# A change to a kernel

A Trainium2 kernel in raw Bass. Each change is traced through the code before it is run; then its result is given, and at the end why.

## The inputs

From the reference program:

~~~python
D_MODEL = 1024
BATCH = 1
SEQ = 512
DEPTH = 2
CONV_WIDTH = 512
CONV_KSIZE = 3
ATTN_HEADS = 8
HEAD_DIM = 64
ATTN_WIDTH = ATTN_HEADS * HEAD_DIM
IDX_HEADS = 8
IDX_DIM = 64
INDEX_TOPK = 256
Q_BLOCK = 128
ROPE_THETA = 10000.0
POOL_WINDOWS = (2, 4, 8, 16)
POOL_GROUPS = 4
POOL_WIDTH = 512
POOL_GROUP_DIM = POOL_WIDTH // POOL_GROUPS
N_BRANCHES = 3
RMS_EPS = 1e-6
IN_SPLITS = (CONV_WIDTH, CONV_WIDTH, CONV_WIDTH, CONV_WIDTH,
             ATTN_WIDTH, ATTN_WIDTH, ATTN_WIDTH, ATTN_WIDTH,
             IDX_HEADS * IDX_DIM, IDX_DIM, IDX_HEADS,
             POOL_WIDTH, POOL_WIDTH,
             N_BRANCHES * D_MODEL)
IN_WIDTH = 4 * CONV_WIDTH + 4 * ATTN_WIDTH + IDX_HEADS * IDX_DIM + IDX_DIM + IDX_HEADS + 2 * POOL_WIDTH + N_BRANCHES * D_MODEL
GRID_W = 64
ATT_Q_HEADS = 8
ATT_KV_HEADS = 2
ATT_Q_W = ATT_Q_HEADS * HEAD_DIM
ATT_KV_W = ATT_KV_HEADS * HEAD_DIM
HY_WIDTH = 512
HY_ORDER = 2
HY_BANDS = 16
HY_EMB = 1 + 2 * HY_BANDS
HY_FFN = 64
def setup_inputs(seed=0):
    out = dict(first_inputs(seed))
    for name, value in second_inputs(seed + 1).items():
        if name != "x":
            out[name + "_2"] = value
    return out
def setup_inputs(seed=0):
    import zlib
    import numpy as np
    out = dict(_drawn_inputs(seed))
    spreads = {}
    factors = {'q_norm_g': 4.753,
     'k_norm_g': 5.339,
     'ln_mix_2': 3.471,
     'attn_qnorm_2': 8.0,
     'attn_knorm_2': 8.0,
     'hy_b1_2': 8.0,
     'hy_b2_2': 6.286,
     'hy_b3_2': 5.17,
     'hy_freq_2': 8.0,
     'gla_b_lr_2': 3.3,
     'gla_onorm_2': 7.817,
     'ln_x_2': 8.0,
     'ln_mem_2': 8.0,
     'x_qnorm_2': 8.0,
     'x_knorm_2': 8.0,
     'ln_mlp_2': 5.617}
    for name, (base, spread) in spreads.items():
        noise = np.random.default_rng([zlib.crc32(name.encode()), seed]).standard_normal(out[name].shape)
        drawn = base * np.exp(spread * noise) if base else spread * noise
        out[name] = __import__('jax').numpy.asarray(drawn.astype(out[name].dtype))
    for name, factor in factors.items():
        out[name] = (out[name] * factor).astype(out[name].dtype)
    return out
~~~

## The kernel

This version passes the check below. Parts that the changes do not touch are left out, as marked.

~~~python
import numpy as np
import concourse.bass as bass
from concourse import mybir
from contextlib import ExitStack
SEQ = 512
DM = 1024
EPS = 1e-6
NEG = -1e30
GONE = -3e38
BIG = 3e38
MAGIC = 12582912.0
NRAW = 3
ARENA = 65
NSP = 3
PB_COLS = 220
NORMS = ["ng0", "ng1", "lnmix0", "lnx0", "lnp0", "lnmix1", "lnx1", "lnp1"]
fp32 = mybir.dt.float32
fp32r = mybir.dt.float32r
ALU = mybir.AluOpType
ACT = mybir.ActivationFunctionType
AX = mybir.AxisListType
class Signal:
    def __init__(self, sem):
        self.sem, self.n, self.at = sem, 0, {}
    def up(self, *tags):
        self.n += 1
        for t in tags:
            self.at[t] = (self.sem, self.n)
        return self.sem, 1
class Landing:
    def __init__(self, sems):
        self.sems, self.n, self.at = sems, 0, {}
    def up(self, tag):
        i = self.n % len(self.sems)
        self.at[tag] = (self.sems[i], 16 * (self.n // len(self.sems) + 1))
        self.n += 1
        return self.sems[i], 16
    def turn(self):
        return self.sems[self.n % len(self.sems)], 16 * (self.n // len(self.sems))
class Waits:
    def __init__(self, e):
        self.e, self.seen = e, {}
    def wait_ge(self, sig, tag):
        if tag in sig.at:
            self.value(*sig.at[tag])
        else:
            sig.at[tag] = (None, 0)
    def value(self, sem, v):
        if sem is not None and v > self.seen.get(id(sem), 0):
            self.seen[id(sem)] = v
            self.e.wait_ge(sem, v)
class Count:
    def op(self, *a, **k):
        return self
# ... lines 55 to 58 left out
    def __init__(self, kind, *a, src=None, w=(), pj=False, s=False, t=False, o=False):
        self.kind, self.a, self.src, self.w = kind, a, src, list(w)
        self.pj, self.s, self.t, self.o = pj, s, t, o
        self.w0 = None
# ... lines 63 to 76 left out
def needs(u):
# ... lines 78 to 92 left out
    if k == "k" and a[0] == "b":
        return [(("ysplit", a[1], 1, 1), 4.0)]
    if k == "gate" and a[0] == "b" and a[2] == 1:
        return [(("ysplit", a[1], 1, 1), 4.0)]
    if k in ("qss", "kss"):
        return [((k[0], *a), 2.8)]
# ... lines 99 to 141 left out
        return [(("gstate", l, hp, 1), 4.0), (("ginside", l, hp, hh), 5.2), (("gy", l, hp, 0) if hh else ("gy", l, hp - 1, 1), 1.6)]
    if k == "gss":
        return [(("gout", *a), 1.2)]
    if k == "gy":
        return [(("gss", *a), 2.4), (("go", *a), 1.8)]
    if k == "mnorm":
        return [(("msq", a[0]), 5.0)]
    if k == "msplit":
        return [(("mnorm", a[0]), 2.8 + 1.6 * a[1])]
    if k == "xkss":
        return [(("xk", *a, 1), 1.8)]
    if k == "xk":
        return [(("msplit", a[0], 3), 2.6)]
    if k == "xq":
        return [(("xsc", a[0], a[1] - 2), 0.0)]
    if k == "xqss":
        return [(("xq", *a, 1), 2.8)]
    if k == "xsc":
        l, hd = a
        return [(("xqss", l, hd), 0.5), (("xsc", l, hd - 1), 6.0)]
    if k == "xnrm":
        return [(("xsc", *a), 5.0)]
    if k == "xtr":
        return [(("xnrm", *a), 2.0)]
    if k == "xpv":
        return [(("xtr", a[0], a[1]), 1.4)]
    if k == "fm1":
        return [(("fm0", *a), 5.0)]
    if k == "fm2":
        return [(("fm1", *a), 10.0)]
    if k in ("tokv", "tokx"):
        l, i = a
        return [(("hy", l, 0 if k == "tokv" else 1, 3), 4.4), ((k, l, i - 2), 1.0)]
    if k == "usplit":
        l, o, i = a
        return [(("inv", l, 0, i), 1.2) if o else (("tokv", l, i), 1.4)]
    if k == "filt":
        l, o, tq, d = a
        return [(("filt", l, o, tq, 0), 0.0) if d else (("fsplit", l, o, tq - 1), 3.0)] + ([(("filt0", l, 1), 4.0)] if o else [])
    if k == "fsplit":
        return [(("filt", *a, 1), 2.6)] + ([(("fspec", a[0], 0, 1), 0.0)] if a[1] else [])
    if k == "fsum":
        return [(("fsplit", *a, 3), 6.0)]
    if k == "fspec":
        l, o, j2 = a
        return [(("fsum", l, o), 1.6)] + ([(("tokx", l, 3), 0.5)] if o else [])
    if k == "uspec":
        l, o, j2 = a
        return [(("usplit", l, o, 3), 2.5)] + ([] if o else [(("fspec", l, 1, 1), 5.0)])
    if k == "ysplit":
        return [(("uspec", *a), 9.0)]
    if k == "hxr":
        return [(("tokx", *a, 3), 1.5), (("fsum", *a, 0), 6.0)]
    if k == "inv":
        return [(("ysplit", a[0], a[1], 1), 6.0)]
    if k == "x2ld":
        return [(("ysplit", a[0], 0, 1), 5.0)]
    if k == "hyout":
        return [(("inv", a[0], 1, 3), 2.2), (("x2ld", a[0]), 3.0)]
    if k == "vturn":
        return [(("vs", a[0]), 1.2)]
    if k == "msq":
        return [(("mld", a[0]), 3.0)]
    if k == "split" and a[0] == "YX":
        return [(("xpv", a[1], a[2] // 2, a[2] % 2), 0.6)]
    return []
def merged(*lists):
    lists = [list(s) for s in lists]
    left = {(u.kind, *u.a) for s in lists for u in s}
    out, ended, t = [], {}, 0.0
    while any(lists):
        heads = []
        for s in lists:
            if s and all(x not in left for x, us in needs(s[0])):
                start = max([t] + [ended[x] + us for x, us in needs(s[0]) if x in ended])
                slack = 0.7 if pe_time(s[0]) else 4.0
                heads.append((start if start > t + slack else t, len(heads), start, s))
        first, _, start, s = min(heads, key=lambda h: h[:2])
        u = s.pop(0)
        if pe_time(u):
            t = start = start + pe_time(u)
        else:
            t = first
        left.discard((u.kind, *u.a))
        ended[(u.kind, *u.a)] = start
        out.append(u)
    return out
def order_of_work(steps):
    plan = []
    def proj(kind, *a, src, w, n=1):
        return Unit(kind, *a, src=src, w=w, pj=True)
    def after_norm(n, first):
        return [Unit("fac", n), first, Unit("facmm", n, pj=True)]
    def out_product(x, name, l, key, src):
        out = []
        for c in range(8):
            if c == 0:
                out += [Unit("xld", x, 0), Unit("xld", x, 1)]
            if c < 6:
                out.append(Unit("xld", x, c + 2))
            out.append(proj("wo", x, c, src=src, w=[(key, l, name, c)]))
            if c:
                out.append(Unit("nadd", x + 1, c - 1))
        return out + [Unit("nadd", x + 1, 7)]
    def gated(kind, l, n, br, y, first, last):
        out = []
        for c in range(8):
            out.append(proj("gate", kind, l, br, c, src=("H", n), w=[(kind, l, "gate", 8 * br + c)]))
            out.append(proj("by", kind, l, br, c, first, last, src=y, w=[(kind, l, "br", br, c)]))
            if last and c:
                out.append(Unit("split", "M", (kind, l), c - 1))
        if last:
            out.append(Unit("split", "M", (kind, l), 7))
        return out
    def two_gated(l, n):
        a = gated("a", l, n, 0, ("YA", ("a", l)), True, False)
        b = gated("a", l, n, 2, ("YC", ("a", l)), False, False)
        return [u for c in range(8) for u in a[2 * c:2 * c + 2] + b[2 * c:2 * c + 2]]
    def block_one(l):
        n = l
        H = ("H", n)
        A = ("a", l)
# ... lines 264 to 292 left out
        def qk(c):
            return [proj("q", "a", l, c, src=H, w=[(*A, "q", c)]), proj("k", "a", l, c, src=H, w=[(*A, "k", c)]),
                    Unit("qss", "a", l, c, pj=True), Unit("kss", "a", l, c, pj=True),
                    Unit("qrope", "a", l, c), Unit("krope", "a", l, c)]
        main += qk(0)
        for c in range(4):
            nxt = qk(c + 1) if c < 3 else []
            for i in range(4):
                main.append(Unit("sc", "a", l, c, i, s=True))
                main += nxt[:2]
                nxt = nxt[2:]
                if i:
                    main.append(Unit("tr", "a", l, c, i - 1, t=True))
                main.append(Unit("nrm", "a", l, c, i))
            main += nxt
            main.append(proj("agate", l, c, src=H, w=[(*A, "agate", c)]))
            main.append(Unit("tr", "a", l, c, 3, t=True))
            main.append(Unit("pv", "a", l, c, o=True))
            main += [Unit("atty", l, c), Unit("split", "YB", A, c)]
        out = after_norm(n, first) + merged(main, sel, side)
        out += gated("a", l, n, 1, ("YB", A), False, True)
        wo = out_product(l, "wo", l, "a", ("M", A))
        if not l:
            return out + wo
        wo = merged(filter_mlp(0), wo)
        return out + wo[:-8] + [Unit("filt0", 0, 0)] + wo[-8:]
    def filter_mlp(l):
        return [Unit("fm0", l), Unit("fm1", l, pj=True), Unit("fm2", l, pj=True)]
    def mix_second(l):
        x = 2 + 3 * l
        H = ("H", x)
        B = ("b", l)
        def hy(part, c):
            return proj("hy", l, part, c, src=H, w=[(*B, "hy", 4 * part + c)])
        def filt(o):
            return [[Unit("filt", l, o, tq, 0, s=True), Unit("filt", l, o, tq, 1, s=True)] for tq in range(4)]
        f0, f1 = filt(0), filt(1)
        out = f0[0] + after_norm(x, hy(0, 0))
        tokens = [Unit("tokv", l, i, t=i < 3, pj=i == 3) for i in range(4)] + [Unit("usplit", l, 0, i) for i in range(4)]
        tokens += [Unit("tokx", l, i, t=i < 3, pj=i == 3) for i in range(4)] + [Unit("hxr", l)]
        for o in range(2):
            for j2 in range(2):
                tokens.append(Unit("uspec", l, o, j2, w=[("dft", "f", j2, l, o)]))
            tokens += [Unit("ysplit", l, o, 0), Unit("ysplit", l, o, 1)]
            for j in range(4):
                tokens.append(proj("inv", l, o, j, src=("Y", (l, o, j // 2)), w=[("dft", "i", j, l, o)]))
                if o == 0:
                    tokens.append(Unit("usplit", l, 1, j))
            if o == 0:
                tokens.append(Unit("x2ld", l))
        tokens += [Unit("hyout", l, c, t=True) for c in range(4)] + [Unit("split", "YB", B, c) for c in range(4)]
        filters = []
        for o, f in enumerate((f0, f1)):
            for c in range(4):
                filters += (f[c] if o or c else []) + [Unit("fsplit", l, o, c)]
            if o == 0:
                filters.append(Unit("filt0", l, 1))
            filters += [Unit("fsum", l, o, pj=True)] + [Unit("fspec", l, o, j2, w=[("dft", "f", j2, l, o)]) for j2 in range(2)]
        parts = [hy(0, c) for c in range(1, 4)] + [hy(2, c) for c in range(4)] + [hy(1, c) for c in range(4)]
        gates = [proj("park", l, c, src=H, w=[("b", l, "gate", 16 + c)]) for c in range(8)]
        def qc(c):
            return [proj("q", "b", l, c, src=H, w=[(*B, "q", c)]), Unit("qss", "b", l, c, pj=True), Unit("qrope", "b", l, c)]
        head = [proj("k", "b", l, 0, src=H, w=[(*B, "k", 0)]), proj("vs", l, src=H, w=[(*B, "v", 0)]),
                Unit("kss", "b", l, 0, pj=True), Unit("krope", "b", l, 0), Unit("vturn", l, t=True)] + qc(0)
        main = head
        for c in range(4):
            nxt = qc(c + 1) if c < 3 else []
            for i in range(4):
                main.append(Unit("sc", "b", l, c, i, s=True))
                main += nxt[:1]
                nxt = nxt[1:]
                if i:
                    main.append(Unit("tr", "b", l, c, i - 1, t=True))
                main.append(Unit("nrm", "b", l, c, i))
            main += [Unit("tr", "b", l, c, 3, t=True), Unit("pv", "b", l, c, o=True), Unit("bsplit", l, c)]
        out += merged(tokens, filters, parts, main, gates, gated("b", l, x, 1, ("YB", B), True, False))
        main = [Unit("rt", x, pj=True), proj("lr", l, src=H, w=[(*B, "lr", 0)])]
        main += [Unit("gfront", l, 0, d, pj=True) for d in range(2)]
        main += [Unit("gscan", l, 0)]
        main += [Unit("gvtok", l, j, src=H, w=[(*B, "gv", j)], s=(j == 0), t=(j == 0)) for j in range(4)]
        for hp in range(2):
            main += [proj("gk", l, hp, src=H, w=[(*B, "gk", hp)]), proj("gq", l, hp, src=H, w=[(*B, "gq", hp)])]
            main += [Unit("gexp", l, hp, 0), Unit("gexp", l, hp, 1), Unit("gmul", l, hp, 0), Unit("gmul", l, hp, 1)]
            main += [Unit("gturn", l, hp, t=True)]
            main += [Unit("gstate", l, hp, 0, s=True), Unit("ginside", l, hp, 0, t=True), Unit("grun", l, hp, 0)]
            main += [Unit("gstate", l, hp, 1, s=True), Unit("ginside", l, hp, 1, t=True), Unit("grun", l, hp, 1)]
# ... lines 379 to 392 left out
    def memory(l):
        B = ("b", l)
        out = [Unit("mld", l), Unit("msq", l), Unit("mnorm", l, pj=True)] + [Unit("msplit", l, j) for j in range(4)]
        for hd in range(4):
            out += [Unit("xk", l, hd, kk, src=("MN", l), w=[(*B, "xk", 2 * hd + kk)], pj=True) for kk in range(2)]
            out += [Unit("xkss", l, hd, pj=True)]
        for half in range(2):
            out += [Unit("xv", l, half, j, src=("MN", l), w=[(*B, "xv", half, j)], t=(j == 0)) for j in range(4)]
        return out
    def cross(l):
        x = 3 + 3 * l
        H = ("H", x)
        B = ("b", l)
        def xq(hd):
            return [proj("xq", l, hd, kk, src=H, w=[(*B, "xq", 2 * hd + kk)]) for kk in range(2)] + [
                Unit("xqss", l, hd, pj=True)]
# ... lines 409 to 417 left out
    def mlp(l, aux):
        x = 4 + 3 * l
        H = ("H", x)
# ... lines 421 to 465 left out
def program(nc, ins, place, out, steps=8):
    ctx = ExitStack()
    with ctx:
        def fixed(name, shape, dt=fp32):
            return ctx.enter_context(nc.sbuf_tensor(name, shape, dt))
        H = fixed("H", [128, 8, 2, 512], fp32r)
        WRAW = fixed("WRAW", [128, NRAW, 1024])
        WSP = fixed("WSP", [128, NSP, 2, 1024], fp32r)
        RN = fixed("RN", [128, 512])
        ACC = fixed("ACC", [128, 512])
        def at(first, name, n, dt=fp32):
            with nc.sbuf_tensor("below_" + name, [128, max(first, 1), 512], fp32) as pad:
                if first:
                    with nc.sbuf_tensor(name, [128, n, 512], dt) as t:
                        return t
            with nc.sbuf_tensor(name, [128, n, 512], dt) as t:
                return t
        YAC, YBP = at(0, "YAC", 16, fp32r), at(16, "YBP", 8, fp32r)
        MS, COSA, SINA = at(24, "MS", 8), at(32, "COSA", 1), at(33, "SINA", 1)
        BIAS, VA4, QA, KA = at(34, "BIAS", 3), at(37, "VA4", 4), at(41, "QA", 2), at(43, "KA", 2)
        PA, PTA, RXA, GA = at(45, "PA", 4), at(49, "PTA", 8), at(57, "RXA", 4), at(62, "GA", 3)
        HR, HU, HY = at(0, "HR", 16, fp32r), at(16, "HU", 8, fp32r), at(0, "HY", 16, fp32r)
        FM, HV, HX, X2 = at(24, "FM", 8), at(40, "HV", 4), at(44, "HX", 4), at(36, "X2", 4)
        FS = at(32, "FS0", 8), at(24, "FS1", 8)
        SKB, FACC, HYT, W3 = (at(48, "SK0", 1), at(64, "SK1", 1)), at(49, "FACC", 2), at(51, "HYT", 2), at(53, "W3", 2)
        HID, WIN, FT, FP = at(55, "HID", 1), at(56, "WIN", 2), at(58, "FT", 4), at(62, "FP", 2)
        US, TS = (at(53, "US0", 4), at(61, "US1", 4)), at(57, "TS", 4)
        FMT = at(50, "FMT", 5)
        YBC, YAB, MB = at(0, "YBC", 8, fp32r), at(8, "YAB", 8, fp32r), at(24, "MB", 16, fp32r)
        MBG = at(24, "MBG", 16)
        MSB = at(16, "MSB", 8)
        COSB, SINB, KB, VB, QB = at(24, "COSB", 1), at(25, "SINB", 1), at(26, "KB", 2), at(28, "VB", 1), at(29, "QB", 2)
        VF, RXB, PB, PTB, GB = at(35, "VF", 1), at(31, "RXB", 4), at(36, "PB", 4), at(40, "PTB", 8), at(61, "GB", 3)
        WL, LR, RST, GV = at(24, "WL", 1), at(25, "LR", 1), at(26, "RST", 1), at(27, "GV", 4)
        LG, ES, GKQ = at(31, "LG", 4), at(35, "ES", 4), at(39, "GKQ", 2)
        KI, QD, AM, SS = at(41, "KI", 2), at(43, "QD", 2), at(45, "AM", 4), at(49, "SS", 4)
        GS = at(53, "GS", 4)
        MN, MT, KM, VM = at(8, "MN", 8, fp32r), at(57, "MT", 4), at(49, "KM", 4), at(53, "VM", 4)
        MACC, KSQ = at(46, "MACC", 1), at(44, "KSQ", 2)
        YX, XQ, XSQ, XP, XPT = at(8, "YX", 16, fp32r), at(24, "XQ", 4), at(28, "XSQ", 4), at(32, "XP", 8), at(40, "XPT", 4)
        YM, XN, MR = at(0, "YM", 32, fp32r), at(32, "XN", 8), at(40, "MR", 4)
        XLS = {0: PA, 1: PA, 2: at(40, "XLB", 4), 3: at(60, "XLC", 4)}
        SQA, SQB, SQC, SQD = at(49, "SQA", 2), at(62, "SQB", 2), at(44, "SQC", 2), at(47, "SQD", 2)
        fixed("ARENA", [128, ARENA, 512])
        CST = fixed("CST", [128, 6, 128])
        PAR = fixed("PAR", [128, PB_COLS])
        EPSC = fixed("EPSC", [128, 2])
        SM = fixed("SM", [128, 16, 16])
        IW = fixed("IW", [128, 32])
        banks = [ctx.enter_context(nc.psum_tensor(f"B{i}", [128, 512], fp32)) for i in range(8)]
        S0, S1, T0, T1, O = 3, 4, 5, 6, 7
        parked = nc.dram_tensor("parked", [2, 12, 128, 512], fp32, kind="Internal").ap()
        xs = [nc.dram_tensor(f"xs{i}", [8, 128, 512], fp32, kind="Internal").ap() for i in range(2)]
# ... lines 519 to 521 left out
        def sem(name):
            return ctx.enter_context(nc.semaphore(name))
# ... lines 524 to 526 left out
        pool_done = Signal(sem("s_pool_done"))
# ... lines 528 to 535 left out
        NW = len(weights)
        def par(name, i=0, rows=128):
            c = place["par", name] + i
            return PAR[0:rows, c:c + 1]
        def rope_number(ab, what, c):
            if ab == "a":
                return {"ik": 0, "iq": 1 + c, "q": 5 + 2 * c, "k": 6 + 2 * c}[what]
            return 0 if what == "k" else 1 + c
        def rope_tiles(ab, what, c):
            r, X = rope_number(ab, what, c), RXA if ab == "a" else RXB
            return X[:, r % 2, :], X[:, 2 + r % 2, :]
        def turned_tile(ab, what, c):
            if what in ("ik", "k"):
                return KB[:, 0, :] if ab == "b" else KA[:, 1 if what == "ik" else c % 2, :]
            return (QA if ab == "a" else QB)[:, c % 2, :]
        def rope_before(ab, l, what, c, back):
            r = rope_number(ab, what, c) - back
            for k, cs in (("ik", (0,)), ("iq", range(4)), ("q", range(4)), ("k", range(4))):
                for i in cs:
                    if (ab == "a" or k in "qk" and (k == "q" or i == 0)) and rope_number(ab, k, i) == r:
                        return ("rope", ab, l, k, i)
            return None
        def residual(n, c):
            if n == 0:
                return MS[:, c, :], landed, ("xin", c)
            if n in (4, 7, 3, 6) or n in (1, 2):
                tile = {1: PA, 2: PA, 3: XLS[2], 6: XLS[2], 4: XLS[3], 7: XLS[3]}[n]
                return tile[:, c % 4, :], dve_done, ("x", n, c)
            return XN[:, c, :], dve_done, ("x", n, c)
        def squares(n):
            return {0: SQA, 1: SQA, 2: SQB, 3: SQD, 6: SQD, 4: SQC, 7: SQC, 5: SQC}[n]
        def halves(t, i):
            return t[:, 2 * i, :], t[:, 2 * i + 1, :]
        def pair_of(name, key, c):
            if name == "YA":
                return halves(YAC, c) if key[0] == "a" else halves(YAB, c)
            if name == "YC":
                return halves(YAC, 4 + c) if key[0] == "a" else halves(YBC, c)
            if name == "YB":
                return halves(YBP, c) if key[0] == "a" else halves(YBC, c)
            if name == "M":
                return halves(YAC, c) if key[0] == "a" else halves(MB, c)
            return halves({"YX": YX, "YM": YM, "U": HU}[name], c)
# ... lines 579 to 594 left out
        def gate_number(ab, br, c):
            if ab == "a":
                return 2 * c + (br == 2) if br != 1 else 16 + c
            return {1: 0, 0: 8}[br] + c
        def gate_tile(ab, l, br, c):
            G = GA if ab == "a" else GB
            if ab == "b" and br == 2:
                return MBG[:, 2 * c + 1, :], None
            last = ab == "a" and br == 1
            free = ("lo", "M", (ab, l), c) if last else ("by", ab, l, br, c)
            return G[:, (gate_number(ab, br, c) + 1) % 2, :], free
        def gate_before(ab, l, br, c):
            n = gate_number(ab, br, c) - 2
            for b in (0, 1, 2) if ab == "a" else (0, 1):
                for i in range(8):
                    if gate_number(ab, b, i) == n:
                        return gate_tile(ab, l, b, i)[1]
            return None
        def sources(src):
            name, key = src
            if name == "H":
                return [(H[:, c, 0, :], H[:, c, 1, :], ("lo", "H", key, c)) for c in range(8)]
            if name == "Y":
                l, o, side = key
                return [(*halves(HY, 4 * side + i), ("ylo", l, o, side, i)) for i in range(4)]
            if name == "MN":
                return [(*halves(MN, k // 2), ("mlo", key, k // 2)) for k in range(8)]
            n = {"YA": 4, "YB": 4, "YC": 4, "M": 8, "YX": 8, "YM": 16}[name]
            return [(*pair_of(name, key, c), ("lo", name, key, c)) for c in range(n)]
# ... lines 624 to 632 left out
        def hyt(u):
            n = turns.index((u.kind, *u.a))
            before = turns[n - 2] if n > 1 and turns[n - 2][1] == u.a[0] else None
            return HYT[:, n % 2, :], before
        def pj(u):
            return banks[(u.pj - 1) % 3]
        def split_weights(i):
            arr, off, n, cols = place[weights[i]]
            m = n * cols
            return [WSP[:, i % NSP, h, 0:m].rearrange("p (n c) -> p n c", n=n) for h in range(2)]
        def token_slice(i):
            return slice(256 * (i % 2) + i // 2, 256 * (i % 2) + 256, 2)
        def tensor(e):
            w = Waits(e)
            drained = {}
            def take(b, sig, tag):
                if b in drained:
                    w.wait_ge(*drained[b])
                drained[b] = (sig, tag)
                return banks[b]
            def take_pj(u):
                return take((u.pj - 1) % 3, act_done if pj_engine[u.pj] else dve_done, ("pj", u.pj))
            def mm3(o, L, R, first, last):
                e.matmul(o, L[0], R[0], start=first, stop=False)
                e.matmul(o, L[0], R[1], start=False, stop=False)
                return e.matmul(o, L[1], R[0], start=False, stop=last)
# ... lines 659 to 679 left out
            def by_token(u, j, bs, ntok, cut):
# ... lines 681 to 683 left out
                for tq in range(ntok):
                    for kk in range(2):
# ... lines 686 to 689 left out
                        R = [x[:, 4 * kk:4 * kk + 4, :].rearrange("p a c -> p (a c)") for x in (hi, lo)]
                        x = mm3(banks[bs[tq]][:, :], (lh[:, sl], ll[:, sl]), R, k == 0, k == 7)
                x.then_inc(*mm_done.up(("w", u.w0), (u.kind, *u.a)))
            def turn(b, src, n, *tags):
                for i in range(n):
                    x = e.transpose(b[:, 128 * i:128 * i + 128], src[i], eye)
                x.then_inc(*mm_done.up(*tags))
            w.wait_ge(landed, "cst")
            for u in plan:
# ... lines 699 to 777 left out
                elif k == "tr":
                    ab, l, c, i = a
                    P = PA if ab == "a" else PB
# ... lines 781 to 786 left out
                elif k == "pv":
                    ab, l, c = a
                    PT = PTA if ab == "a" else PTB
# ... lines 790 to 824 left out
                elif k in ("tokv", "tokx"):
# ... lines 826 to 829 left out
                    turn(b, [FM[:, f0 + c, token_slice(i)] for c in range(4)], 4, (k, *a))
                elif k in ("fspec", "uspec"):
                    l, o, j2 = a
                    w.wait_ge(lo_done, u.w0)
                    hi, lo = split_weights(u.w0)
                    for q, bank in enumerate((S0, S1, O, T0)):
                        b = take(bank, act_done if q == 2 or k == "uspec" and q == 0 else dve_done, ("half", q, k, *a))
                        for i in range(2):
                            tq = 2 * (q % 2) + i
                            r, tag = (4 * (q // 2) + tq, ("flo", l, o, tq, q // 2)) if k == "fspec" else (tq, ("ulo", l, o, tq))
                            w.wait_ge(dve_done, tag)
                            x = mm3(b[:, :], (hi[:, 2 * q + i, :], lo[:, 2 * q + i, :]), halves(HR if k == "fspec" else HU, r),
                                    i == 0, i == 1)
                        x.then_inc(*mm_done.up(("half", q, k, *a), *([("w", u.w0), (k, *a)] if q == 3 else [])))
# ... lines 844 to 958 left out
        def scalar(e):
            w = Waits(e)
            def next_halves(i):
                if i >= NW:
                    return
                arr, off, n, cols = place[weights[i]]
                w.wait_ge(raw_in[i % NRAW], i)
                if i >= NSP:
                    w.wait_ge(mm_done, ("w", i - NSP))
                e.activation(WSP[:, i % NSP, 0, 0:n * cols], WRAW[:, i % NRAW, 0:n * cols], ACT.Copy).then_inc(*hi_done.up(i))
            def silu(u, o, f, *tag):
                w.wait_ge(dve_done, ("scaled", u.pj))
                e.activation(o, pj(u)[:, :], f).then_inc(*act_done.up(("pj", u.pj), *tag))
            def square_and_copy(u, sq, o, g, n, *tags):
                e.activation(sq, pj(u)[:, 0:n], ACT.Square).then_inc(*act_done.up(tags[0]))
                e.activation(o, pj(u)[:, 0:n], ACT.Copy, scale=g).then_inc(*act_done.up(("pj", u.pj), tags[1]))
# ... lines 975 to 980 left out
            for u in plan:
# ... lines 982 to 1067 left out
                elif k in ("vtok", "gvtok") and a[1] == 3:
# ... lines 1069 to 1072 left out
                    V = VA4 if k == "vtok" else GV
# ... lines 1074 to 1123 left out
                elif k == "tr":
                    ab, l, c, i = a
                    nk = i + 1 if ab == "a" else 4
                    PT = PTA if ab == "a" else PTB
# ... lines 1128 to 1133 left out
                elif k in ("fm1", "fm2"):
# ... lines 1135 to 1137 left out
                    e.activation(o, FMT[0:64, 4, :], ACT.Sin).then_inc(*act_done.up(("sin", l, h)))
                elif k == "fsplit":
                    l, o, tq = a
                    for d in range(2):
# ... lines 1142 to 1157 left out
                elif k == "usplit":
                    l, o, i = a
                    w.wait_ge(*u_ready(l, o, i))
                    e.activation(halves(HU, i)[0], HV[:, i, :], ACT.Copy).then_inc(*act_done.up(("uhi", l, o, i)))
                elif k in ("fspec", "uspec"):
                    l, o, j2 = a
                    if k == "fspec" and l and o == 0:
                        for c in range(8):
                            w.wait_ge(landed, ("xs", 5, c))
                    for h, b in enumerate((S0, O)):
                        if k == "fspec" and h == 0:
                            continue
                        w.wait_ge(mm_done, ("half", 2 * h, k, *a))
                        e.activation(spectrum(k, o, j2)[1 + 2 * h], banks[b][:, :], ACT.Copy).then_inc(
                            *act_done.up(("half", 2 * h, k, *a)))
                elif k == "ysplit":
                    l, o, j2 = a
                    for side, i, t in y_parts(o, j2):
                        w.wait_ge(dve_done, ("ysum", l, o, side, i))
                        e.activation(halves(HY, 4 * side + i)[0], t, ACT.Copy).then_inc(*act_done.up(("yhi", l, o, side, i)))
# ... lines 1178 to 1284 left out
        def gpsimd(e):
            w = Waits(e)
            def next_rest(i):
                if i >= NW:
                    return
                arr, off, n, cols = place[weights[i]]
                m = n * cols
                w.wait_ge(hi_done, i)
                e.tensor_tensor(WSP[:, i % NSP, 1, 0:m], WRAW[:, i % NRAW, 0:m], WSP[:, i % NSP, 0, 0:m].bitcast(fp32),
                                ALU.subtract).then_inc(*lo_done.up(i))
            for i in range(NSP - 1):
                next_rest(i)
            own = [0]
            for u in plan:
# ... lines 1299 to 1314 left out
                elif k == "pu":
                    l, g = a
                    src, s = MS[:, g % 2, :], 1
                    if g:
                        w.wait_ge(dve_done, ("pp", l, g - 1))
                    w.wait_ge(dve_done, ("pu", l, g))
                    for r in range(g + 1):
                        o = MS[:, 2 + r % 2, :]
                        if r:
                            w.wait_ge(pool_done, ("win", l, g, r - 1))
                        e.tensor_tensor(o[:, s:512], src[:, s:512], src[:, 0:512 - s], ALU.add).then_inc(
                            *pool_done.up(("winsum", l, g, r)))
                        e.tensor_copy(o[:, 0:s], src[:, 0:s]).then_inc(*pool_done.up(("win", l, g, r)))
                        src, s = o, 2 * s
                elif k == "fsplit":
                    l, o, tq = a
                    if tq:
                        w.wait_ge(dve_done, ("flo", l, o, tq - 1, 1))
                    w.wait_ge(dve_done, ("f", l, o, tq, 1))
                    e.tensor_tensor(FP[:, 1, :], FT[:, tq % 2, :], FT[:, 2 + tq % 2, :], ALU.subtract).then_inc(
                        *pool_done.up(("fd", l, o, tq)))
                    for d in range(2):
                        if tq or d:
                            w.wait_ge(act_done, ("fabs", l, o, tq, d))
                            if (tq, d) != (0, 1):
                                w.wait_ge(pool_done, ("facc", l, o, tq, 0) if d else ("facc", l, o, tq - 1, 1))
                            e.tensor_tensor(FACC[:, o, :], FACC[:, o, :], FT[:, 2 * d + tq % 2, :], ALU.add).then_inc(
                                *pool_done.up(("facc", l, o, tq, d)))
                elif k == "hxr":
                    l = a[0]
                    w.wait_ge(dve_done, ("rn", l, 0))
                    for j in range(4):
                        w.wait_ge(act_done, ("tokx", l, j))
                        e.tensor_tensor(HX[:, j, :], HX[:, j, :], FACC[:, 0, :], ALU.mult).then_inc(*pool_done.up((k, l, j)))
                elif k == "uspec":
                    l, o, j2 = a
                    U, F = spectrum(k, o, j2), spectrum("fspec", o, j2)
                    t3, t4 = terms(j2)[2:]
                    w.wait_ge(pool_done, ("facc", l, 1, 3, 1))
                    w.wait_ge(dve_done, ("half", 1, k, *a))
                    e.tensor_tensor(t3, U[1], F[1], ALU.mult).then_inc(*pool_done.up(("m0", *a)))
                    w.wait_ge(dve_done, ("half", 3, k, *a))
                    e.tensor_tensor(t4, U[3], F[3], ALU.mult).then_inc(*pool_done.up(("m1", *a)))
                    w.wait_ge(pool_done, ("m0", *a))
                    e.tensor_tensor(F[1], U[3], F[1], ALU.mult).then_inc(*pool_done.up(("m2", *a)))
                    w.wait_ge(pool_done, ("m1", *a))
                    e.tensor_tensor(F[3], U[1], F[3], ALU.mult).then_inc(*pool_done.up(("m3", *a)))
                    e.tensor_tensor(t3, t3, t4, ALU.subtract).then_inc(*pool_done.up(("re1", *a)))
                    w.wait_ge(pool_done, ("m3", *a))
                    e.tensor_tensor(F[3], F[3], F[1], ALU.add).then_inc(*pool_done.up(("im1", *a)))
                elif k == "ginside":
                    l, hp, hh = a
                    for d in range(2):
                        mk = (maskf if d == 0 else maskb).unsqueeze(1).to_broadcast([128, 4, 128])
                        x = AM[:, 2 * hh + d, :].rearrange("p (i c) -> p i c", c=128)
                        w.wait_ge(dve_done, ("gclamp", l, hp, hh, d))
                        e.tensor_tensor(x, x, mk, ALU.mult).then_inc(*pool_done.up(("gm", l, hp, hh, d)))
                    w.wait_ge(pool_done, ("gm", l, hp, hh, 1))
                    e.tensor_tensor(AM[:, 2 * hh, :], AM[:, 2 * hh, :], AM[:, 2 * hh + 1, :], ALU.add).then_inc(
                        *pool_done.up(("gmask", l, hp, hh)))
                elif k == "w1":
                    l, half, c = a
                    w.wait_ge(dve_done, (k, *a))
                    t = MR[:, c % 4, :]
                    e.tensor_tensor(t, t, t, ALU.mult).then_inc(*pool_done.up((k, *a)))
        def vector(e):
            w = Waits(e)
            def by_factor(u, o, n=None):
                w.wait_ge(mm_done, (u.kind, *u.a))
                return e.tensor_tensor(o, pj(u)[:, :], RN[:, :], ALU.mult)
            def in_bank(u):
                w.wait_ge(mm_done, (u.kind, *u.a))
                e.tensor_tensor(pj(u)[:, :], pj(u)[:, :], RN[:, :], ALU.mult).then_inc(*dve_done.up(("scaled", u.pj)))
            def rest(hi, lo, src, *tags):
                e.tensor_tensor(lo, src, hi.bitcast(fp32), ALU.subtract).then_inc(*dve_done.up(*tags))
            def rope(ab, l, what, c):
                x, o = rope_tiles(ab, what, c)[0], turned_tile(ab, what, c)
                cos, sin = (COSA, SINA) if ab == "a" else (COSB, SINB)
                t = (ab, l, what, c)
                w.wait_ge(landed, ("cos", ab, l))
                w.wait_ge(landed, ("sin", ab, l))
                for i in range(4):
                    w.wait_ge(landed, ("rot", *t, i))
                    if ab == "b":
                        w.wait_ge(landed, ("rot0", *t, i))
                e.tensor_tensor(o, o, sin[:, 0, :], ALU.mult).then_inc(*dve_done.up(("rot", *t)))
                e.tensor_tensor(x, x, cos[:, 0, :], ALU.mult).then_inc(*dve_done.up(("cosx", *t)))
                w.wait_ge(dve_done, ("cosx", *t))
                e.tensor_tensor(o, o, x, ALU.add).then_inc(*dve_done.up(("turned" if what == "k" else "rope", *t)))
            def short_conv(src, ready, o, w3, mid, *tags):
                w.wait_ge(dve_done, ready)
                e.tensor_scalar(o, src, w3[mid], None, ALU.mult).then_inc(*dve_done.up(("conv", *ready)))
                taps = [j for j in range(3) if j != mid]
                for n, j in enumerate(taps):
                    d = j - mid
                    a, b = (slice(-d, 512), slice(0, 512 + d)) if d < 0 else (slice(0, 512 - d), slice(d, 512))
                    w.wait_ge(dve_done, ("conv", *ready) if n == 0 else ("conv1", *ready))
                    e.scalar_tensor_tensor(o[:, a], src[:, b], w3[j], o[:, a], ALU.mult, ALU.add).then_inc(
                        *dve_done.up(*([("conv1", *ready)] if n == 0 else tags)))
            def sine(l, h, b, fr):
# ... lines 1415 to 1419 left out
                w.wait_ge(dve_done, ("s1", l, h))
                e.tensor_scalar(n, n, MAGIC, None, ALU.subtract).then_inc(*dve_done.up(("s2", l, h)))
                c1 = 6.28125
                c2 = float(np.float32(2 * np.pi - c1))
# ... lines 1424 to 1434 left out
            for u in plan:
# ... lines 1436 to 1439 left out
                if k == "nadd":
# ... lines 1441 to 1444 left out
                    e.scalar_tensor_tensor(H[:, c, 1, :], x, par(NORMS[n], c), H[:, c, 0, :].bitcast(fp32), ALU.mult,
                                           ALU.subtract).then_inc(*dve_done.up(("lo", "H", n, c)))
                    w.wait_ge(act_done, ("nsq", n, c))
                    if c:
# ... lines 1449 to 1503 left out
                elif k == "pp":
# ... lines 1505 to 1509 left out
                    w.wait_ge(pool_done, ("win", l, g, g))
                    e.scalar_tensor_tensor(p, src, 1.0 / (2 << g), uu, ALU.mult, ALU.subtract).then_inc(*dve_done.up(("pp0", l, g)))
                    w.wait_ge(dve_done, ("pp0", l, g))
                    e.tensor_tensor(p[:, 0:16], src[:, 0:16], GA[:, 1, 16 * g:16 * g + 16], ALU.mult).then_inc(
                        *dve_done.up(("pp1", l, g)))
                    w.wait_ge(dve_done, ("pp1", l, g))
                    e.tensor_tensor(p[:, 0:16], p[:, 0:16], uu[:, 0:16], ALU.subtract).then_inc(*dve_done.up((k, *a)))
                elif k == "pmix":
                    l, g = a
# ... lines 1519 to 1630 left out
                elif k == "tr":
                    ab, l, c, i = a
                    nk = i + 1 if ab == "a" else 4
                    PT = PTA if ab == "a" else PTB
# ... lines 1635 to 1681 left out
                elif k == "filt":
# ... lines 1683 to 1693 left out
                    if d:
# ... lines 1695 to 1698 left out
                        e.tensor_tensor(FP[:, 0, :], FT[:, tq % 2, :], f, ALU.add).then_inc(*dve_done.up(("fs", l, o, tq)))
                elif k == "fsplit":
                    l, o, tq = a
                    for d in range(2):
# ... lines 1703 to 1730 left out
                elif k in ("fspec", "uspec"):
                    l, o, j2 = a
                    X, F = spectrum(k, o, j2), spectrum("fspec", o, j2)
                    for h, b in enumerate((S1, T0)):
                        odd = banks[b][:, :]
                        if k == "fspec" and h == 0:
                            w.wait_ge(mm_done, ("half", 0, k, *a))
                            w.wait_ge(dve_done, ("skip", l, o))
# ... lines 1739 to 1745 left out
                        p, q = (X[1], odd) if h == 0 else (odd, X[3])
                        e.tensor_tensor(X[2 * h + 1], p, q, ALU.subtract).then_inc(*dve_done.up(("half", 2 * h + 1, k, *a)))
                    if k == "fspec":
                        continue
                    w.wait_ge(pool_done, ("facc", l, 1, 3, 1))
                    w.wait_ge(dve_done, ("whole", 1, k, *a))
                    t1, t2 = terms(j2)[:2]
                    e.tensor_tensor(t1, X[0], F[0], ALU.mult).then_inc(*dve_done.up(("p0", *a)))
                    e.tensor_tensor(t2, X[2], F[2], ALU.mult).then_inc(*dve_done.up(("p1", *a)))
# ... lines 1755 to 1757 left out
                    e.tensor_tensor(F[2], X[0], F[2], ALU.mult).then_inc(*dve_done.up(("p3", *a)))
                    e.tensor_tensor(t1, t1, t2, ALU.subtract).then_inc(*dve_done.up(("re0", *a)))
                    w.wait_ge(dve_done, ("p3", *a))
                    e.tensor_tensor(F[2], F[2], F[0], ALU.add).then_inc(*dve_done.up(("im0", *a)))
                elif k == "ysplit":
                    l, o, j2 = a
                    F, T = spectrum("fspec", o, j2), terms(j2)
                    parts = y_parts(o, j2)
                    for h, (p, q, ready) in enumerate(((T[0], T[2], "re"), (F[2], F[3], "im"))):
                        w.wait_ge(dve_done, (ready + "0", *a))
                        w.wait_ge(pool_done, (ready + "1", *a))
                        (s1, i1, d), (s0, i0, _) = parts[2 * h:2 * h + 2]
                        e.tensor_tensor(d, p, q, ALU.subtract).then_inc(*dve_done.up(("ysum", l, o, s1, i1)))
                        w.wait_ge(dve_done, ("ysum", l, o, s1, i1))
                        e.tensor_tensor(p, p, q, ALU.add).then_inc(*dve_done.up(("ysum", l, o, s0, i0)))
# ... lines 1773 to 1803 left out
                elif k == "gscan":
# ... lines 1805 to 1811 left out
                    for d in range(2):
                        lg, B = LG[:, 2 * hp + d, :], ES[:, 2 * hp + d, :]
                        w.wait_ge(act_done, ("gln", l, hp, d))
                        w.wait_ge(dve_done, ("gmin", l, hp, d))
                        e.tensor_tensor(lg, lg, B, ALU.subtract).then_inc(*dve_done.up(("glog", l, hp, d)))
                    for d in range(2):
                        lg, B = LG[:, 2 * hp + d, :], ES[:, 2 * hp + d, :]
# ... lines 1819 to 1829 left out
                elif k == "gexp":
# ... lines 1831 to 1835 left out
                    e.tensor_tensor(lg.rearrange("p (n c) -> p n c", c=64), last.to_broadcast([128, 8, 64]), B3,
                                    ALU.subtract).then_inc(*dve_done.up(("gdiff", *a)))
                elif k == "gmul":
                    l, hp, d = a
# ... lines 1840 to 1964 left out
        def sync(e):
            w = Waits(e)
            stores = 0
            def load(o, src, tag):
                w.value(*landed.turn())
                e.dma_start(o, src).then_inc(*landed.up(tag))
            def next_raw(i):
                if i >= NW:
                    return
                arr, off, n, cols = place[weights[i]]
                if i >= NRAW:
                    w.wait_ge(lo_done, i - NRAW)
                src = ins[arr][off:off + 128 * n * cols].rearrange("(p m) -> p m", p=128)
                e.dma_start(WRAW[:, i % NRAW, 0:n * cols], src).then_inc(*raw_in[i % NRAW].up(i))
# ... lines 1979 to 2001 left out
            for u in plan:
# ... lines 2003 to 2061 left out
                elif k == "filt0":
# ... lines 2063 to 2070 left out
                    for tq in range(2):
                        load(WIN[:, tq, :], ins["win"][tq], ("win", l, o, tq))
                elif k == "fsplit" and a[2] < 2:
                    l, o, tq = a
                    w.wait_ge(dve_done, ("f", l, o, tq, 1))
# ... lines 2076 to 2118 left out
        xpv_pj = {(u.a[0], 2 * u.a[1] + u.a[2]): u.pj for u in plan if u.kind == "xpv"}
        def spectrum(k, o, j2):
            x, first = (FS[o], 4 * j2) if k == "fspec" else (US[j2], 0)
            return [x[:, first + n, :] for n in range(4)]
        def terms(j2):
            return [TS[:, n, :] for n in range(4)] if j2 == 0 else [US[0][:, n, :] for n in (0, 2, 1, 3)]
        def y_parts(o, j2):
            F, T = spectrum("fspec", o, j2), terms(j2)
            return ((1, j2, T[1]), (0, j2, T[0]), (0, 2 + j2, F[0]), (1, 2 + j2, F[2]))
        def u_ready(l, o, i):
            if o:
                return (dve_done, ("hyv", l, 0, i))
            return (act_done, ("tokv", l, i))
        def first_of_stage(u):
            return ("w", u.w0 - 1)
# ... lines 2134 to 2140 left out
        def _(e):
            tensor(e)
        @block.vector
        def _(e):
            vector(e)
        @block.scalar
        def _(e):
            scalar(e)
        @block.gpsimd
        def _(e):
            gpsimd(e)
        @block.sync
        def _(e):
            sync(e)
def tables():
# ... lines 2156 to 2184 left out
    L = 512
# ... lines 2186 to 2198 left out
def layout(x):
# ... lines 2200 to 2203 left out
    def fm(w):
        n = w.shape[0] // 128
        return w.reshape(n, 128, w.shape[1]).transpose(1, 0, 2)
    def add(arr, key, w):
        lst = flat.setdefault(arr, [0, []])
        n, cols = w.shape[1], w.shape[2]
        place[key] = (arr, lst[0], n, cols)
        lst[0] += w.size
        lst[1].append(np.ascontiguousarray(w).reshape(-1))
    def chunks(arr, l, name, w, c0=0):
        for c in range(w.shape[1] // 128):
            add(arr, (arr[1], l, name, c0 + c), fm(w[:, 128 * c:128 * c + 128]))
    def tok(arr, key, w):
        for j in range(4):
            v = w[256 * j:256 * j + 256].reshape(2, 128, 512).transpose(1, 0, 2).reshape(128, 8, 128)
            add(arr, key + (j,), v)
# ... lines 2220 to 2264 left out
    for j in range(4):
        sl = slice(128 * j, 128 * j + 128)
        if j < 2:
            add("wd", ("dft", "f", j), np.concatenate([fm(k[n][:, sl]) for n in ("C", "Sn")], 1))
        add("wd", ("dft", "i", j), np.concatenate([fm(k[n].T[0:256, sl]) for n in ("C", "Sn")], 1))
        for d in "fi" if j < 2 else "i":
            for l in range(2):
                for o in range(2):
                    place["dft", d, j, l, o] = place["dft", d, j]
    for arr, (_, lst) in flat.items():
        ins[arr] = np.concatenate(lst)
    par = []
    def col(name, a):
        place["par", name] = sum(q.shape[1] for q in par)
        b = np.zeros((128, a.shape[1]), np.float32)
        b[0:a.shape[0]] = a
        par.append(b)
    def vec(name, a):
        col(name, a.reshape(-1, 128).T)
# ... lines 2284 to 2319 left out
def kernel(**inputs):
    import concourse.bacc as _bacc
    from concourse.bass_utils import run_bass_kernel_spmd as _run
    arrays, place = layout({n: np.asarray(a) for n, a in inputs.items()})
    nc = _bacc.Bacc("TRN2", target_bir_lowering=False, num_devices=1)
    aps = {n: nc.dram_tensor(f"in_{n}", a.shape, mybir.dt.from_np(a.dtype), kind="ExternalInput").ap()
           for n, a in arrays.items()}
    out = nc.dram_tensor("out_x", [8, 128, 512], mybir.dt.float32, kind="ExternalOutput").ap()
    program(nc, aps, place, out)
    r = _run(nc, [{f"in_{n}": a for n, a in arrays.items()}], core_ids=[0])
    o = np.asarray(r.results[0]["out_x"])
    return np.ascontiguousarray(o.reshape(1024, 512).T).reshape(1, 512, 1024)
~~~

## The check

Each version is built for the chip and then run in the instruction-level simulator with its race detector on. The run must end, and the outputs must be finite and agree with the reference within bounds. A version can fail by a data race, a semaphore race, a deadlock, NaN or inf, wrong values, a read of memory that it has not written, or a refusal by the build. The simulator fills memory that was never written with NaN and refuses most reads of bytes that still belong to an earlier tile.

## Change 1, to the kernel above

~~~diff
--- before.py
+++ after.py
@@ -181,7 +181,7 @@
     if k == "fsplit":
         return [(("filt", *a, 1), 2.6)] + ([(("fspec", a[0], 0, 1), 0.0)] if a[1] else [])
     if k == "fsum":
-        return [(("fsplit", *a, 3), 6.0)]
+        return [(("fsplit", *a, 3), 10.0)]
     if k == "fspec":
         l, o, j2 = a
         return [(("fsum", l, o), 1.6)] + ([(("tokx", l, 3), 0.5)] if o else [])
@@ -190,6 +190,8 @@
         return [(("usplit", l, o, 3), 2.5)] + ([] if o else [(("fspec", l, 1, 1), 5.0)])
     if k == "ysplit":
         return [(("uspec", *a), 9.0)]
+    if k == "uim":
+        return [(("uspec", *a), 5.0)]
     if k == "hxr":
         return [(("tokx", *a, 3), 1.5), (("fsum", *a, 0), 6.0)]
     if k == "inv":
@@ -333,7 +335,7 @@
         for o in range(2):
             for j2 in range(2):
                 tokens.append(Unit("uspec", l, o, j2, w=[("dft", "f", j2, l, o)]))
-            tokens += [Unit("ysplit", l, o, 0), Unit("ysplit", l, o, 1)]
+            tokens += [Unit("uim", l, o, 0), Unit("uim", l, o, 1), Unit("ysplit", l, o, 0), Unit("ysplit", l, o, 1)]
             for j in range(4):
                 tokens.append(proj("inv", l, o, j, src=("Y", (l, o, j // 2)), w=[("dft", "i", j, l, o)]))
                 if o == 0:
@@ -1355,11 +1357,14 @@
                     e.tensor_tensor(t3, U[1], F[1], ALU.mult).then_inc(*pool_done.up(("m0", *a)))
                     w.wait_ge(dve_done, ("half", 3, k, *a))
                     e.tensor_tensor(t4, U[3], F[3], ALU.mult).then_inc(*pool_done.up(("m1", *a)))
-                    w.wait_ge(pool_done, ("m0", *a))
+                    w.wait_ge(pool_done, ("m1", *a))
+                    e.tensor_tensor(t3, t3, t4, ALU.subtract).then_inc(*pool_done.up(("re1", *a)))
+                elif k == "uim":
+                    l, o, j2 = a
+                    U, F = spectrum("uspec", o, j2), spectrum("fspec", o, j2)
+                    w.wait_ge(pool_done, ("re1", *a))
                     e.tensor_tensor(F[1], U[3], F[1], ALU.mult).then_inc(*pool_done.up(("m2", *a)))
-                    w.wait_ge(pool_done, ("m1", *a))
                     e.tensor_tensor(F[3], U[1], F[3], ALU.mult).then_inc(*pool_done.up(("m3", *a)))
-                    e.tensor_tensor(t3, t3, t4, ALU.subtract).then_inc(*pool_done.up(("re1", *a)))
                     w.wait_ge(pool_done, ("m3", *a))
                     e.tensor_tensor(F[3], F[3], F[1], ALU.add).then_inc(*pool_done.up(("im1", *a)))
                 elif k == "ginside":
~~~

### Trace

1. Hunks in order.
- `needs`: the delay for "fsum" goes from 6.0 to 10.0; it affects plan order only.
- `needs`: new kind "uim" follows ("uspec", *a) by 5.0.
- `tokens`: the order becomes uspec(o,0), uspec(o,1), uim(o,0), uim(o,1), ysplit(o,0), ysplit(o,1).
- gpsimd: "uspec" keeps m0, m1 and then re1 (waiting on m1). m2, m3 and im1 move to the new "uim", which waits on re1. Buffers: US0 and US1, TS, FS[o]. Semaphore: `pool_done`.

2. Buffers in arena rows. US0 is rows 53-56, TS is 57-60, US1 is 61-64. FS0 is 32-39 and FS1 is 24-31. `spectrum("uspec", o, j2)` returns `US[j2][:, 0..3, :]`. `terms(0)` is TS[0..3]. `terms(1)` is `[US[0][:, n, :] for n in (0, 2, 1, 3)]`. So for j2 = 1, t1 = US0[0], t2 = US0[2], t3 = US0[1] and t4 = US0[3]. The terms of j2 = 1 reuse the spectrum of j2 = 0.

3. Old GpSimd program order for o = 0:
- uspec(0,0): m0 writes TS[2] = US0[1]·F[1]; m1 writes TS[3] = US0[3]·F[3]; m2 reads US0[3]; m3 reads US0[1]; re1; wait m3; im1.
- uspec(0,1): m0 writes US0[1] = US1[1]·FS0[5]; m1 writes US0[3] = US1[3]·FS0[7].
The reads of US0[1] and US0[3] by m2 and m3 came first. `w.wait_ge(pool_done, ("m3", *a))` stood between them and the overwrite.

4. New GpSimd program order. `merged` pops each list from its head (`u = s.pop(0)`), so the order within `tokens` is kept. For l = 0, o = 0:
- uspec(0,0): m0, m1, wait m1, re1 on TS[2].
- uspec(0,1): m0 `e.tensor_tensor(t3, U[1], F[1], ALU.mult)` with t3 = US0[1]; m1 writes t4 = US0[3]; wait m1; `t3 = t3 - t4` writes US0[1].
- uim(0,0): U = US0, F = FS0[0..3]. m2 is `F[1] = U[3]·F[1]` and reads US0[3]. m3 is `F[3] = U[1]·F[3]` and reads US0[1].
- uim(0,1): U = US1, F = FS0[4..7].

5. Does uim(0,0) still read the j2 = 0 spectrum? No. US0[3] now holds US1[3]·FS0[7], and US0[1] holds the real part re1 of j2 = 1. So `im1` for j2 = 0, FS0[3] = m3 + m2, is formed from products of the other frequency block. "ysplit" then takes `(F[2], F[3], "im")` into `ysum`, and from there it reaches HY and the inverse transform. The same happens at o = 1 (FS1) and at l = 1. The values are finite products of spectra.

6. Is that read ordered after the overwrite, or does it race? Suppose the `pool_done` count before uspec(0,0) is n. Then m0 = n+1, m1 = n+2 and re1 = n+3. Any increments from other units shift the next ones: for uspec(0,1), m0' = p+1, m1' = p+2 and re1' = p+3, with p ≥ n+3.
- uim(0,0) runs `w.wait_ge(pool_done, ("re1", *a))` with a = (l,o,0), which is value n+3. `Waits.value` emits a wait only if `v > self.seen.get(id(sem), 0)`. The value seen is already p+2, from the m1' wait, so nothing is emitted.
- m2 reads US0[3], written by m1' at p+2, which was waited on. That read is ordered.
- m3 reads US0[1], last written by re1' at p+3. No wait for p+3 precedes it. The first such wait is in uim(0,1), after it.

7. Could an interleaved unit close that gap? It would need a `pool_done` wait of at least p+3, or a cross-engine wait that implies it, between uspec(0,1) and uim(0,0).
- "fsplit" units for both o are done by then. uspec(o=0) needs ("fspec", l, 1, 1), which follows every fsplit in `filters`.
- "hxr" precedes uspec in `tokens`.
- "ginside" and "w1" belong to later stages.
- The head of the gpsimd loop (lines 1299-1314, with `next_rest`) is left out. The printed `next_rest` waits only on `hi_done` and increments `lo_done`.
The printed lines leave re1' writing US0[1] and m3 reading it with only queue order between them.

8. Is queue order enough on GpSimd? The Trainium skill, "GPSIMD Engine Reference", states that completion gates whoever waits on the semaphore and does not hold back the next Pool instruction. Here each core reads its own partitions, but the kernel guards every same-engine read-after-write with a `pool_done` wait, and this one has none. It is an unordered write and read of SBUF row 54.

9. Remaining places.
- re1 of j2 = 0 reads TS[2] and TS[3]; waiting for m1 = n+2 covers m0 = n+1.
- m2 overwrites F[1], which m0 read earlier; the seen value p+2 covers that.
- uim(0,1) waits p+3, then reads US1[1] and US1[3], whose `dve_done` ("half", 1/3) waits were made in uspec(0,1).
- ysplit waits on "re1" and "im1", both raised by units earlier in the plan, so no cycle forms.
- All operands are SBUF fp32, legal for GpSimd.
- `pe_time` is left out, so its handling of "uim" is not shown. The longer fsum delay changes no dependency, since `needs` still holds it behind fsplit 3.

10. Weighing. Wrong imaginary parts for j2 = 0 are certain, but they show only at the output comparison. The unwaited read of US0[1] by m3 of uim(l,o,0) after re1 of uspec(l,o,1) is in the program on every schedule and occurs earlier, at l = 0, o = 0. The forecast is a data race first, with wrong values next if an unseen wait closes the gap.

Verdict before the run: it fails with a data race (chance of passing: 3 in 100).

### Result

The version failed with a data race.

~~~text
RaceCondition: Single-core race (core 0)
READ(US0) without proper synchronization with prior op WRITE(US0) which is Pool instruction #318, but this READ is only synchronized with Pool instructions through #317.
Prior Instruction I-27469 :  PL TensorTensor wait:S[s_pool_done]>=87 out=[dt.float32@US0_set+512:[[2048, 128], [1, 512]]] in=[dt.float32@US0_set+512:[[2048, 128], [1, 512]], dt.float32@US0_set+1536:[[2048, 128], [1, 512]]] op=AluOpType.subtract  update:S[s_pool_done]++1
Current Instruction I-27471 :  PL TensorTensor out=[dt.float32@FS0_set+1536:[[4096, 128], [1, 512]]] in=[dt.float32@US0_set+512:[[2048, 128], [1, 512]], dt.float32@FS0_set+1536:[[4096, 128], [1, 512]]] op=AluOpType.mult  update:S[s_pool_done]++1
~~~

## Trying a fix

Steps 4 to 6 found it: I-27469 is re1 of uspec(o,1), Pool instruction #318, writing US0[1] after waiting for 87; I-27471 is m3 of uim(o,0). A wait alone would leave wrong products, so uim(o,0) must come before uspec(o,1) reuses US0.

~~~diff
--- before.py
+++ after.py
@@ -335,6 +335,6 @@
         for o in range(2):
             for j2 in range(2):
-                tokens.append(Unit("uspec", l, o, j2, w=[("dft", "f", j2, l, o)]))
-            tokens += [Unit("uim", l, o, 0), Unit("uim", l, o, 1), Unit("ysplit", l, o, 0), Unit("ysplit", l, o, 1)]
+                tokens += [Unit("uspec", l, o, j2, w=[("dft", "f", j2, l, o)]), Unit("uim", l, o, j2)]
+            tokens += [Unit("ysplit", l, o, 0), Unit("ysplit", l, o, 1)]
             for j in range(4):
                 tokens.append(proj("inv", l, o, j, src=("Y", (l, o, j // 2)), w=[("dft", "i", j, l, o)]))
~~~

With the order uspec 0, uim 0, uspec 1, uim 1, both m2 and m3 read the first spectrum, and the wait for m3 before im1 stands ahead of the writes to US0[1] and US0[3]. Each uim waits for its own re1. The ysplit waits still point backwards, and no buffer is added. The remaining risk is a plan order in merged that meets a dependency in left-out lines; it looks small. Chance of passing: 88 in 100.

The patched version passed the check.

The run confirms that the new unit order clears the race and that the outputs agree with the reference; the patched version was not run on a chip. It cures the fault, because uim(o,0) now reads its own spectrum. It gives up placing both "uspec" units ahead of both "uim" units, but keeps the split and re1 ahead of m2. The longer "fsum" delay was not tested alone.

## Why change 1 failed

The rule comes from the message: in the check, a Pool read of bytes that an earlier Pool instruction wrote needs a wait or an explicit drain that covers that write, and queue order does not count. Before the change, m2 and m3 read US0 first, and `w.wait_ge(pool_done, ("m3", *a))` preceded the overwrite.

A chip would be harmed, by the code: stale or fresh, US0[1] holds j2 = 1 products, so `im1` of j2 = 0 is wrong (not run).

The trace in hindsight. The trace reached the real cause. Step 6 decided it: m3 reads US0[1], written at p+3, with only p+2 seen.

One detail of steps 6 and 9 is false. The first wait that covers p+3 is not in uim(0,1): it is `w.wait_ge(pool_done, ("m3", *a))` in uim(0,0), a higher count, after which `Waits.value` drops the p+3 wait of uim(0,1). That wait also comes after the read by m3, so the race stands.

Step 7 rested on the left-out head of the gpsimd loop; the result settles that no unseen wait closes the gap. Step 9 left open the unseen `pe_time`; the build went through. FS0 in the message confirms o = 0 in step 10; l = 0 is likely, not named. The second fault, the wrong values of step 5, was never reached by a run of its own. The patched version lacks it, since uim(o,0) reads US0 before uspec(o,1) overwrites it, and its outputs agree with the reference.

To carry over. When a unit is split and its second half is moved later in the plan, resolve each operand through helpers such as `terms` and `spectrum`, and check whether a unit now placed in between reuses those rows as scratch. Then check that the bytes still hold the value that the moved half needs, and that some wait before its read covers their last write. A count already seen is enough only if it is no lower than that write's count.
